# A change to a kernel

A Trainium2 kernel in raw Bass. Each change is traced through the code before it is run; then its result is given, and at the end why.

## The inputs

From the reference program:

~~~python
D_MODEL = 1024
BATCH = 1
SEQ = 256
DEPTH = 2
D_FF = 2816
NORM_EPS = 1e-6
NSA_HEADS = 8
NSA_KV_HEADS = 2
NSA_GROUP = NSA_HEADS // NSA_KV_HEADS
NSA_HEAD_DIM = 64
CMP_BLOCK = 32
CMP_STRIDE = 16
SEL_BLOCK = 64
SEL_TOPK = 16
WINDOW = 512
Q_BLOCK = 128
ROPE_THETA = 10000.0
FORCE_SCORE = 1e4
SSD_HEADS = 16
SSD_HEAD_DIM = 64
SSD_D_INNER = SSD_HEADS * SSD_HEAD_DIM
SSD_GROUPS = 2
SSD_STATE = 128
SSD_CONV = 4
SSD_CHUNK = 128
SSD_NORM_EPS = 1e-5
RWKV_HEAD_DIM = 64
RWKV_HEADS = D_MODEL // RWKV_HEAD_DIM
DECAY_LORA = 64
AAA_LORA = 64
GATE_LORA = 160
RWKV_GN_EPS = 64e-5
N_EVEN = (DEPTH + 1) // 2
N_ODD = DEPTH // 2
NSA_Q_W = NSA_HEADS * NSA_HEAD_DIM
NSA_KV_W = NSA_KV_HEADS * NSA_HEAD_DIM
SSD_XBC = SSD_D_INNER + 2 * SSD_GROUPS * SSD_STATE
IN_SPLITS = (NSA_Q_W, NSA_KV_W, NSA_KV_W, NSA_KV_W, NSA_KV_W, NSA_KV_W, NSA_KV_W,
             NSA_HEADS * 3, SSD_D_INNER, SSD_XBC, SSD_HEADS)
IN_WIDTH = sum(IN_SPLITS)
MIX_OUT_WIDTH = NSA_Q_W + SSD_D_INNER
def setup_inputs(seed=0):
    out = dict(first_inputs(seed))
    for name, value in second_inputs(seed + 1).items():
        if name != "x":
            out[name + "_2"] = value
    return out
def setup_inputs(seed=0):
    import zlib
    import numpy as np
    out = dict(_drawn_inputs(seed))
    spreads = {}
    factors = {'a_cmp_pe_k': 64.0,
     'a_cmp_pe_v': 8.0,
     'c_w1': 8.0,
     'c_w2': 8.0,
     'c_ln_b': 4.487,
     'gdn_norm_w_2': 64.0,
     'moe_group_b_2': 25.653,
     'moe_expert_b_2': 30.569}
    for name, (base, spread) in spreads.items():
        noise = np.random.default_rng([zlib.crc32(name.encode()), seed]).standard_normal(out[name].shape)
        drawn = base * np.exp(spread * noise) if base else spread * noise
        out[name] = __import__('jax').numpy.asarray(drawn.astype(out[name].dtype))
    for name, factor in factors.items():
        out[name] = (out[name] * factor).astype(out[name].dtype)
    return out
~~~

## The kernel

This version passes the check below. Parts that the changes do not touch are left out, as marked.

~~~python
from contextlib import ExitStack
import numpy as np
import concourse.bass as bass
import concourse.mybir as mybir
from concourse.alu_op_type import AluOpType as ALU
F32 = mybir.dt.float32
F32R = mybir.dt.float32r
ACT = mybir.ActivationFunctionType
AX = mybir.AxisListType.X
P = 128
D = 1024
T = 256
C = D // P
# ... lines 14 to 20 left out
FFN_BLOCKS = 2816 // FB
# ... lines 22 to 45 left out
def rows_slot(w):
    return w.reshape(2, P, D).transpose(1, 0, 2).reshape(P, SLOT)
def slot_of_expert():
    return [12 * (x // 4) + x % 4 + 1 + sum((2, 3)[:x // 4]) for x in range(N_EXP)]
def gain_slot(g):
    row = np.zeros((P, SLOT), np.float32)
    row[:, 0:D] = g
# ... lines 53 to 93 left out
def lay_out(a):
# ... lines 95 to 97 left out
    def by_columns(w):
        for n in range(0, w.shape[1], FB):
            slots.append(columns_slot(w[:, n:n + FB]))
# ... lines 101 to 108 left out
    for layer in range(2):
# ... lines 110 to 114 left out
        if layer == 0:
# ... lines 116 to 118 left out
            by_columns(xbc)
            by_columns(z)
            pair = [h for j in range(4) for h in (j, j + 4)]
            by_columns(np.concatenate([q[:, h * 64:h * 64 + 64] for h in pair], 1))
            by_columns(np.concatenate([kc, vc, ks, kw], 1))
            by_columns(np.concatenate([vs, vw], 1))
            for w1 in (a["a_cmp_w1_k"][0], a["a_cmp_w1_v"][0]):
                w1 = w1.reshape(32, 64, 64).transpose(1, 0, 2).reshape(64, SLOT)
                slots.append(np.concatenate([w1, w1], 0))
            wo = a["ab_w_out"][0]
            wo = np.concatenate([wo[h * 64:h * 64 + 64] for h in pair] + [wo[512:]], 0)
# ... lines 130 to 136 stand in the diff
            for n in ("k", "v"):
                pe = a[f"a_cmp_pe_{n}"][0].T
                pk.add(f"cmp_pe_{n}", np.concatenate([pe, pe], 0))
                pk.add(f"cmp_w2_{n}", a[f"a_cmp_w2_{n}"][0])
            for k in range(4):
                pk.features(f"ssd_conv{k}", a["b_conv_w"][0, k, 0])
            pk.features("ssd_conv_b", a["b_conv_b"][0])
            pk.rows("dt_bias", a["b_dt_bias"][0])
            pk.rows("a_log", a["b_a_log"][0])
            pk.features("d_skip", np.repeat(a["b_d_skip"][0], 64))
            pk.features("ssd_norm", a["b_norm_w"][0])
# ... lines 148 to 154 stand in the diff
            lora = np.zeros((P, 2, D), np.float32)
            lora[:64, 0], lora[:64, 1] = a["c_w2"][0], a["c_a2"][0]
# ... lines 157 to 166 stand in the diff
                pk.features(n, a[f"c_{n}"][0].reshape(-1))
        gated(a["ffn2_w_gate"][layer], a["ffn2_w_up"][layer], a["ffn2_w_down"][layer])
        slots.append(gain_slot(a["norm_gains"][layer, 5]))
    pk.features("c", a["c_2"][0])
    for i in range(2):
        pk.features(f"ada_b{i}", a["ada_b_2"][i])
        for n in range(4):
            pk.features(f"b{i}_norm{n}", a["norm_w_2"][i, n])
        if i == 0:
            for j in range(4):
                for part in range(3):
                    by_columns(a["conv_in_w_2"][0][:, part * D + j * FB:part * D + (j + 1) * FB])
# ... lines 179 to 181 left out
        else:
            turns = [m for j in range(C) for m in (16 + j, 24 + j)]
            by_columns(np.concatenate([a["gdn_in_w_2"][0][:, m * P:(m + 1) * P] for m in [*range(16), *turns]], axis=1))
# ... lines 185 to 203 left out
    x = a["x"][0].reshape(TT, P, D).transpose(1, 0, 2)
    return np.ascontiguousarray(x), slots, pk
class Signals:
    def __init__(self, nc, ctx):
# ... lines 208 to 210 left out
        self.engine, self.stage, self.real = None, "", False
# ... lines 212 to 233 left out
    def up(self, name, *key):
        if not self.real:
            assert self.engine_of.setdefault(name, self.engine) == self.engine, name
            self.used_in.setdefault(name, set()).add(self.stage)
# ... lines 238 to 240 left out
    def ge(self, name, *key):
        if not self.real:
            return None, 0
        return self.sems[name], self.values[name, key]
# ... lines 245 to 260 left out
    def take(self, e, key, *used_up, of=(4, 5, 6, 7)):
        b = of[self.turn % len(of)]
        self.turn += 1
        for signal in self.until.get(b, ()):
            e.wait_ge(*self.k.ge(*signal))
        self.until[b] = used_up
        self.place[key] = b
        return self.k.bank[b]
    def at(self, *key):
        return self.k.bank[self.place.get(key, 0)]
class Weights:
# ... lines 272 to 276 left out
    def load(self, loc, mem, *conditions):
# ... lines 278 to 282 left out
        self.where[i] = (loc, mem, 16 * self.loaded[loc])
        self.order.append((i, loc, mem, conditions))
    def extra(self, mems, n_slots, conditions):
        self.extra_end = self.to_use + n_slots
        for n, mem in enumerate(mems):
            self.load(RING + n, mem, *conditions)
    def dram(self, i):
        return i - sum(j < i for j in self.chosen)
    def take(self):
        self.to_use += 1
        return self.to_use - 1
    def mem(self, i):
        return self.where[i][1]
    def landed(self, i):
        return self.k.slot_in[self.where[i][0]], self.where[i][2]
    def done(self, i, *signals):
        loc, mem, _ = self.where[i]
        self.load(loc, mem, *signals)
class Kernel:
    def __init__(self, nc, x_in, w_in, pack_in, out, n_slots, at, first):
# ... lines 303 to 306 left out
        self.signals = Signals(nc, c)
        self.up, self.ge = self.signals.up, self.signals.ge
# ... lines 309 to 314 left out
        self.x, self.h, self.y = sb("x_sb", [P, TT, D]), sb("h_sb", [P, C, T]), sb("y_sb", [P, C, T])
# ... lines 316 to 326 left out
        self.modulation = Modulation(self)
# ... lines 328 to 343 left out
    def sync_program(self, e):
        e.dma_start(self.x[:, :, :], self.x_in).then_inc(self.x_in_done, 16)
        e.dma_start(self.pk[:, 0:self.first], self.pack_in[:, 0:self.first]).then_inc(self.first_in, 16)
        for i, loc, mem, conditions in self.weights.order:
            if i == 3:
                e.dma_start(self.pk[:, self.first:], self.pack_in[:, self.first:]).then_inc(self.params_in, 16)
            for stage in self.stages:
                if stage.sync_at == i:
                    stage.sync(e)
            for signal in conditions:
                e.wait_ge(*self.ge(*signal))
            if i in self.weights.chosen:
                stage, m = self.weights.chosen[i]
                e.dma_start(mem, stage.chosen_slot(e, m)).then_inc(self.slot_in[loc], 16)
            else:
                e.dma_start(mem, self.w_in[self.weights.dram(i)]).then_inc(self.slot_in[loc], 16)
        for stage in self.stages:
            if stage.sync_at == self.weights.n_slots:
                stage.sync(e)
        last = self.stages[-1].n
        for q in range(TT):
            for f in range(2):
                e.wait_ge(*self.ge("x_new", last, q, f))
                e.dma_start(self.out[:, q, f * 512:f * 512 + 512], self.x[:, q, f * 512:f * 512 + 512]).then_inc(self.output_out, 16)
        e.wait_ge(self.output_out, 16 * 2 * TT)
    def in_order(self):
        for stage in self.stages:
            self.signals.stage = type(stage).__name__
            yield stage
# ... lines 373 to 375 left out
    def tensor_program(self, e):
        self.first_inputs(e)
        for stage in self.in_order():
            stage.pe(e)
    def vector_program(self, e):
        self.first_inputs(e)
        self.stages[0].head_dve(e)
        for stage in self.in_order():
            stage.dve(e)
    def scalar_program(self, e):
        self.first_inputs(e)
        self.stages[0].head_act(e)
        for stage in self.in_order():
            stage.act(e)
    def pool_program(self, e):
        self.first_inputs(e)
        self.stages[0].early_pool(e)
        for stage in self.in_order():
            stage.pool(e)
    def programs(self, run):
        run("PE", self.tensor_program)
        run("DVE", self.vector_program)
# ... lines 398 to 400 left out
    def build(self):
        def count(engine, program):
            self.signals.engine = engine
            program(Counting())
        self.programs(count)
        self.signals.restart()
# ... lines 407 to 409 left out
        on = {"PE": block.tensor, "DVE": block.vector, "ACT": block.scalar, "POOL": block.gpsimd, "SP": block.sync}
        def emit(engine, program):
            self.signals.engine = engine
            on[engine](program)
# ... lines 414 to 419 left out
def row_half(w, n):
    return w[:, n * D:(n + 1) * D]
class Stage:
    sync_at = -1
    def __init__(self, k):
        self.k, self.n = k, len(k.stages)
        self.mem, self.on_pool = ExitStack(), set()
        self.gain_row = k.h_tok[:, 1, :]
        self.setup()
        self.mem.close()
        k.stages.append(self)
    def sb(self, name, shape, dtype=F32, stack=None):
        return (stack or self.mem).enter_context(self.k.nc.sbuf_tensor(f"{name}_{self.n}", shape, dtype))
# ... lines 433 to 463 left out
    def squares_act(self, e, q):
# ... lines 465 to 469 left out
        e.activation(k.x_dev[:, q:q + 1], k.x_sums[:, q:q + 1], ACT.Sqrt, scale=1.0 / D, bias=k.par("eps", 0, 1)).then_inc(*k.up("x_deviation", n, q))
# ... lines 471 to 474 left out
    def head_act(self, e):
# ... lines 476 to 483 left out
        e.activation(k.x_dev[:, 1:2], k.x_sums[:, 2:3], ACT.Sqrt, scale=1.0 / D, bias=k.x_part[:, 0:1]).then_inc(*k.up("x_deviation", n, 1))
# ... lines 485 to 488 left out
    def head_dve(self, e):
# ... lines 490 to 493 left out
        e.tensor_scalar(k.x_part[:, 0:1], k.x_sums[:, 1:2], 1.0 / D, NORM_EPS, ALU.mult, ALU.add).then_inc(*k.up("x_part", n))
# ... lines 495 to 501 left out
        cut = slice(f * 512, f * 512 + 512)
# ... lines 503 to 505 left out
    def sums_pe(self, e, key, squares, signals):
        k, w = self.k, squares[0].shape[-1]
        ps = k.banks.take(e, (self.n, key), ("deviation", self.n, key))
        for c, sq in enumerate(squares):
            if c == 0 or signals[c] != signals[c - 1]:
                e.wait_ge(*k.ge(*signals[c]))
# ... lines 512 to 561 left out
    def plan_gain(self):
        w = self.k.weights
        self.gain_at = w.take()
        self.gain_row = w.mem(self.gain_at)[:, 0:D]
        w.done(self.gain_at, ("x_new", self.n, 1, 1))
# ... lines 567 to 580 left out
    def back_act(self, e, scale=1.0):
        k, n = self.k, self.n
        s2 = 1.0 / (D * scale * scale)
# ... lines 584 to 594 left out
    def back_dve(self, e, gain_in, scale=1.0):
# ... lines 596 to 598 left out
        for q in range(TT):
            for f in range(2):
# ... lines 601 to 604 left out
                if f == 0:
                    e.tensor_scalar(k.y_part[:, q:q + 1], k.y_sums[:, b:b + 1], s2 / D, s2 * NORM_EPS, ALU.mult, ALU.add).then_inc(*k.up("out_part", n, q))
# ... lines 607 to 621 left out
    def product_buffers(self, stack, chunks=C, depth=3):
        self.x_r = self.sb(f"source_hi_lo{len(self.units)}", [P, 2, chunks, T], F32R, stack)
        self.w_r = self.sb(f"weight_hi_lo{len(self.units)}", [P, depth, 2, D], F32R, stack)
        self.depth, self.unit0 = depth, len(self.units)
    def plan_units(self, n_slots, half, on_pool=0):
        k = self.k
        for _ in range(n_slots):
            i = k.weights.take()
            for n in range(2):
                u = len(self.units)
                self.units.append((i, half(k.weights.mem(i), n), self.w_r[:, (u - self.unit0) % self.depth], u - self.depth if u - self.depth >= self.unit0 else None))
                if u - self.unit0 < on_pool:
                    self.on_pool.add(u)
            k.weights.done(i, self.lo_key(u), self.lo_key(u - 1))
# ... lines 636 to 641 left out
        i, src, w, before = self.units[u]
# ... lines 643 to 648 left out
        i, src, w, before = self.units[u]
# ... lines 650 to 661 left out
    def source_act(self, e, tag, src, signals, free=None, bias=None):
        k = self.k
        for c in range(len(signals)):
            if free is not None and c == 0:
                e.wait_ge(*k.ge(*free))
            if signals[c] is not None:
                e.wait_ge(*k.ge(*signals[c]))
# ... lines 669 to 718 left out
class Ffn(Stage):
# ... lines 720 to 723 left out
    def setup(self):
# ... lines 725 to 729 left out
        self.d_r = self.sb("down_hi_lo", [P, 2, 2, D], F32R)
# ... lines 731 to 747 left out
    def plan_gate_up(self, j):
        w, n, b = self.k.weights, self.n, j // 2
        if j % 2 == 0:
            taken = [w.take() for _ in range(3)]
            self.slots[b] = taken + [w.mem(i) for i in taken]
        else:
            for m in range(2):
                w.done(self.slots[b][m], self.lo_key("gate_up", j, m), self.lo_key("gate_up", j - 1, m))
    def plan_down(self, b, fc):
        if fc:
            self.k.weights.done(self.slots[b][2], self.lo_key("down", b, fc))
# ... lines 759 to 765 left out
    def down_parts(self, b, fc):
        return self.slots[b][5][:, fc * D:(fc + 1) * D], self.d_r[:, fc, 0, :], self.d_r[:, fc, 1, :]
# ... lines 768 to 843 left out
    def dve(self, e):
# ... lines 845 to 849 left out
        for b in range(FFN_BLOCKS):
# ... lines 851 to 857 left out
            last = b == FFN_BLOCKS - 1
            if not last:
# ... lines 860 to 863 left out
            for split in before if last else behind:
# ... lines 865 to 958 left out
class Conv(Stage):
    TAPS = 3
    def setup(self):
# ... lines 962 to 965 left out
        self.product_buffers(self.mem)
# ... lines 967 to 1057 left out
class Moe(Stage):
    QUADS = N_EXP // 4
    BUSIEST = 12
    UNITS = QUADS + 1
# ... lines 1062 to 1064 left out
    def setup(self):
# ... lines 1066 to 1080 left out
        self.h_tok = sb("h_tokens_hi_lo", [P, 2, TT, D], F32R)
# ... lines 1082 to 1088 left out
        self.out = sb("expert_out_hi_lo", [P, 2, D], F32R)
# ... lines 1090 to 1092 left out
        self.gain_row = self.hc[:, :, :].rearrange("p c s -> p (c s)")[:, 0:D]
# ... lines 1094 to 1113 left out
    def take_unit(self, p):
        w = self.k.weights
        slots = [w.take() for _ in range(3 * self.tiles(p))]
        self.expert_slots.append([(s, w.mem(s)) for s in slots])
    def unit_done(self, p, m):
        n, x = self.n, self.tiles(p)
        for i, _ in self.expert_slots[p][m * x:(m + 1) * x]:
            self.k.weights.done(i, (("packed_gate", n, p), ("packed_up", n, p), ("packed_down", n, p, 1))[m])
# ... lines 1122 to 1124 left out
    def shared_done(self, m, b):
        self.k.weights.done(self.shared_slots[b][m], (("shared_gate", "shared_up", "shared_down")[m], self.n, b))
# ... lines 1127 to 1248 left out
    def shared_gate_pe(self, e, b, fc):
        k, n = self.k, self.n
        i = self.shared_slots[b][0]
        wt = k.weights.mem(i)
# ... lines 1253 to 1260 left out
    def shared_up_pe(self, e, b):
        k, n = self.k, self.n
        i = self.shared_slots[b][1]
        wt = k.weights.mem(i)
# ... lines 1265 to 1270 left out
    def shared_down_pe(self, e, b):
        k, n = self.k, self.n
        i = self.shared_slots[b][2]
        wd = k.weights.mem(i)
        e.wait_ge(*k.weights.landed(i))
        e.wait_ge(*k.ge("shared_hidden", n, b, 1))
        for fc in range(2):
            for y in range(4):
                mm = e.matmul(k.bank[y][:, :], self.hid[:, fc, y // 2 * P:y // 2 * P + P], wd[:, fc * D + y % 2 * 512:fc * D + y % 2 * 512 + 512],
# ... lines 1280 to 1312 left out
    def busiest_dve(self, e):
# ... lines 1314 to 1317 left out
        done = lambda j: e.wait_ge(*k.ge("busiest", n, j))
# ... lines 1319 to 1321 left out
        done(0)
        e.tensor_reduce(key, spare, AX, ALU.max).then_inc(*up(1))
        done(1)
        e.tensor_tensor(isb, spare, key.to_broadcast([P, N_EXP]), ALU.is_equal).then_inc(*up(2))
        done(2)
        e.scalar_tensor_tensor(out=spare, in0=isb, scalar=-float(CAP), in1=self.counts[:, :], op0=ALU.mult, op1=ALU.add).then_inc(*up(3))
        done(3)
        e.tensor_reduce(less, spare, AX, ALU.max).then_inc(*up(4))
        done(4)
        e.tensor_scalar(self.flag, less, float(CAP), None, ALU.is_gt).then_inc(*k.up("flag", n))
        e.tensor_tensor(spare, isb, k.par("slot_of_expert"), ALU.mult).then_inc(*up(5))
        done(5)
        e.tensor_reduce(slot, spare, AX, ALU.add).then_inc(*up(6))
        done(6)
        for m in range(3):
            e.tensor_scalar(self.slot_no[:, m:m + 1], slot, float(self.first_slot + 4 * m), None, ALU.add).then_inc(*k.up("busiest_slot", n, m))
        for j, (of, value) in enumerate(((self.rank, self.busy_rank), (self.gates, self.busy_gate))):
            if j:
                e.wait_ge(*k.ge("gates", n, TT - 1))
                done(8)
            e.tensor_tensor(prod[:, :, :], of[:, :, :], by_token, ALU.mult).then_inc(*up(7 + 2 * j))
            done(7 + 2 * j)
            e.tensor_reduce(value[:, :, :], prod[:, :, :], AX, ALU.add).then_inc(*up(8 + 2 * j))
        done(8)
        e.tensor_scalar(self.busy_rank[:, :, 0], self.busy_rank[:, :, 0], -float(CAP), None, ALU.add).then_inc(*up(11))
        done(11)
        e.tensor_tensor(self.busy_sel[:, :, :], k.par("places").unsqueeze(1).to_broadcast([P, TT, CAP]), self.busy_rank[:, :, :].to_broadcast([P, TT, CAP]), ALU.is_equal).then_inc(*up(12))
        done(12)
        done(10)
# ... lines 1351 to 1482 left out
    def packed_down_pe(self, e, p, m):
# ... lines 1484 to 1487 left out
        for fc in range(2):
            for x in range(tiles):
# ... lines 1490 to 1493 left out
                mm = e.matmul(ps[x * CAP:(x + 1) * CAP, :], self.turned[:, at:at + CAP], wd[:, fc * D + m * 512:fc * D + (m + 1) * 512], start=fc == 0, stop=fc == 1)
# ... lines 1495 to 1505 left out
        cut = slice(m * 512, (m + 1) * 512)
# ... lines 1507 to 1509 left out
    def scatter_pe(self, e, p):
# ... lines 1511 to 1516 left out
        last = p == self.UNITS - 1
        for b in range(4):
            for part in range(2):
                mm = e.matmul(k.bank[b][:, :], self.scatter[0:r, b // 2 * P:b // 2 * P + P], self.out[0:r, part, b % 2 * 512:b % 2 * 512 + 512],
                              start=p == 0 and part == 0, stop=last and part == 1, skip_group_check=True)
            if last:
                mm.then_inc(*k.up("y_done", n, b))
        if not last:
# ... lines 1525 to 1612 left out
    def chosen_slot(self, e, m):
        k = self.k
        if not k.signals.real:
# ... lines 1616 to 1630 left out
    def overflow_pe(self, e, over):
        k, late = self.k, self.late_name
        with self.overflow_begin(e, over):
# ... lines 1634 to 1637 left out
            for x in range(N_EXP):
# ... lines 1639 to 1644 left out
                for fc in range(2):
# ... lines 1646 to 1651 left out
                    for b in range(4):
                        mm = e.matmul(k.bank[b][:, :], self.hid[:, fc, b // 2 * P:b // 2 * P + P], self.extra[:, 2, fc * D + b % 2 * 512:fc * D + b % 2 * 512 + 512],
# ... lines 1654 to 1742 left out
class ChunkInverse:
    def __init__(self, stage, levels, side):
        self.stage, self.k, self.levels, self.side = stage, stage.k, levels, side
        self.steps = 1 + 2 * (len(levels) - 1)
# ... lines 1747 to 1749 left out
    def key(self, *what):
        return (self.stage.n, self.tag, self.side, *what)
# ... lines 1752 to 1757 left out
    def pe(self, e, s):
# ... lines 1759 to 1766 left out
        l, last = (s + 1) // 2, (s + 1) // 2 == len(self.levels) - 1
# ... lines 1768 to 1779 left out
        if not last:
# ... lines 1781 to 1793 left out
    def dve(self, e, s):
# ... lines 1795 to 1802 left out
        elif s % 2 == 0:
            l, last = (s + 1) // 2, (s + 1) // 2 == len(self.levels) - 1
# ... lines 1805 to 1808 left out
            m = 4 if last else 8
            e.tensor_tensor(T_[:, 0:m, :], T_[:, 0:m, :], chunked(k.banks.at(*self.key("xt", l)), 0, m), ALU.add).then_inc(*k.up("inv_sum", *self.key(l)))
    def pool(self, e, s):
        k, b = self.k, self.buf
        if s % 2 == 0:
            l = s // 2 + 1
            if l >= len(self.levels):
                return
            if l == 1:
                e.wait_ge(*k.ge("inv_start", *self.key(1)))
            else:
                e.wait_ge(*k.ge("inv_nl_t", *self.key(l - 1)))
            e.tensor_tensor(b["nl"][:, :, :], self.nt, each(k.par(f"chunk_level{self.levels[l]}")), ALU.mult).then_inc(*k.up("inv_nl", *self.key(l)))
# ... lines 1822 to 1828 stand in the diff
        k = self.k
        for g in range(len(self.slots), len(self.slots) + groups):
            taken = [k.weights.take() for _ in range(4)]
            self.slots.append([(i, k.weights.mem(i)) for i in taken])
            for i in taken:
                k.weights.done(i, ("mod_product", g))
    def restart(self):
# ... lines 1836 to 1842 stand in the diff
            elif engine == "ACT":
                self.step_act(e, t // 4, t % 4)
            else:
                self.step_dve(e, t // 4, t % 4)
    def step_pe(self, e, g, s):
        k = self.k
        if s == 1 and g:
            self.columns_pe(e, g - 1)
        if g == self.GROUPS:
            return
        if s == 0:
            if g != 1:
                e.wait_ge(*(k.ge("mod_added", g - 2) if g else k.ge("silu_c")))
# ... lines 1856 to 1863 left out
    def columns_pe(self, e, g):
        k = self.k
        e.wait_ge(*k.ge("mod_row", g))
# ... lines 1867 to 1869 left out
    def step_act(self, e, g, s):
        k = self.k
        if s == 3 and g < self.GROUPS:
# ... lines 1873 to 1875 left out
            e.activation(k.mod_rows[:, g % 2, :], k.bank[2 + g % 2][:, 0:FB], ACT.Copy).then_inc(*k.up("mod_row", g))
    def step_dve(self, e, g, s):
        if s != 1 or g == 0:
            return
        k, (i, r) = self.k, divmod(g - 1, self.LAYER)
# ... lines 1881 to 1883 left out
        e.tensor_tensor(part(r), k.bank[2 + (g - 1) % 2][:, FB:FB + C], k.par(f"ada_b{i}")[:, r * C:(r + 1) * C], ALU.add).then_inc(*k.up("mod_added", g - 1))
        if r < self.LAYER - 1:
            return
        e.wait_ge(*k.ge("mod_added", g - 1))
# ... lines 1888 to 1890 left out
        e.tensor_tensor(gain[:, i, 3, :], part(5), k.par(f"b{i}_norm3"), ALU.mult).then_inc(*k.up("modulation", i))
class Rwkv(Stage):
    KAPPA = float(np.exp(-0.5))
    LEVELS = (1, 2, 4, 8, 16, 32)
    def setup(self):
# ... lines 1896 to 1903 left out
        k.modulation.plan(1)
# ... lines 1905 to 1907 left out
        self.hw, self.one_less = self.m0[:, 0:2, :], isb("one_less_ka", [P, C])
        self.less_mu = isb("one_less_mu", [P, C])
        self.product_buffers(inner, depth=3)
        self.x_r_in = self.x_r
        self.plan_units(4, column_half)
        s = [w.take() for _ in range(3)]
        self.lora = [(i, w.mem(i)) for i in s[:2]]
        w.done(s[0], ("lora_hidden", self.n, 1))
        w.done(s[1], ("lora_hidden", self.n, 3))
        self.lora.append((s[2], w.mem(s[2])))
# ... lines 1918 to 1923 stand in the diff
        self.nak, self.rbk, self.tok, self.lv, self.bufs = ([{}, {}] for _ in range(5))
        chunk_sb = lambda m, n: isb(m, [P, n, 4, 64])
        def masked(z):
            for par in range(2):
                self.nak[z][par] = chunk_sb(f"n_ak{z}{par}", 2)
        def tokens(z):
            for par in range(2):
                self.rbk[z][par] = chunk_sb(f"rb_rk{z}{par}", 2)
            for m in "BKV":
                self.tok[z][m] = isb(f"{m}_tokens{z}", [P, 4, P])
            self.lv[z] = chunk_sb(f"LakV{z}", 2)
        masked(0)
        tokens(0)
        for par in range(2):
            for m in ("nl", "x"):
                self.bufs[par][m] = isb(f"{m}{par}", [P, 4, 64])
        masked(1)
        tokens(1)
        for par in range(2):
            self.bufs[par]["T"] = chunk_sb(f"T{par}", 2)
        self.W, self.U = chunk_sb("W", 2), chunk_sb("U", 2)
        self.S, self.Stmp = [isb(f"state{i}", [P, 4, 64]) for i in range(2)], isb("state_sum", [P, 4, 64])
# ... lines 1946 to 1958 stand in the diff
    def mixed(self, x):
        return (self.m0, self.sg, self.a, self.k.y, self.r, self.v)[x]
    def mix_dve(self, e, x, c):
        k = self.k
        e.scalar_tensor_tensor(out=self.mixed(x)[:, c, :], in0=self.xx[:, c, :], scalar=k.par(f"mu{self.MU[x]}")[:, c:c + 1], in1=k.h[:, c, :],
                               op0=ALU.mult, op1=ALU.add).then_inc(*k.up("mixed", self.n, x, c))
    def first_mix_act(self, e, c):
        k, n = self.k, self.n
        if c < C:
            e.wait_ge(*k.ge(*self.h_key(c)))
# ... lines 1969 to 1992 left out
    def pe(self, e):
        k, n = self.k, self.n
        self.begin(e)
        self.norm_pe(e, lambda: k.modulation.fill(e, "PE", 1))
        k.modulation.fill(e, "PE", 3)
# ... lines 1998 to 2011 left out
        for h in range(2):
# ... lines 2013 to 2015 left out
            for c in range(C):
                ps = k.banks.take(e, (n, "lora", h, c), ("lora_sigmoid", n, h, c))
                e.matmul(ps[:, 0:T], w[0:64, h * D + c * P:h * D + (c + 1) * P], self.hw[0:64, h, :], start=True, stop=True).then_inc(*k.up("lora_out", n, h, c))
# ... lines 2019 to 2040 left out
    def gate_pe(self, e, m):
        k, n = self.k, self.n
        i, w = self.gate_w
        ps = k.banks.take(e, (n, "gate", m), ("gate_weighed", n, m, 1))
        e.wait_ge(*k.weights.landed(i))
        for x in range(2):
            c, o = 2 * m + x, ps[:, x * T:x * T + T]
            e.matmul(o, w[:, c * P:(c + 1) * P], self.g_hid[:, 0, :], start=True, stop=False)
            mm = e.matmul(o, w[0:32, D + c * P:D + (c + 1) * P], self.g_hid[0:32, 1, :], start=False, stop=True)
        mm.then_inc(*k.up("gate_out", n, m))
    def gate_dve(self, e, it, m):
# ... lines 2052 to 2054 left out
        e.wait_ge(*k.ge("gate_out", n, m))
# ... lines 2056 to 2145 left out
    def way_out_pe(self, e):
# ... lines 2147 to 2152 left out
        e.wait_ge(*k.ge("mod_added", k.modulation.GROUPS - 1))
# ... lines 2154 to 2190 left out
    def act(self, e):
# ... lines 2192 to 2199 left out
        k.modulation.fill(e, "ACT", 4)
# ... lines 2201 to 2254 left out
    def dve(self, e):
# ... lines 2256 to 2267 left out
        k.modulation.fill(e, "DVE", 4)
# ... lines 2269 to 2339 left out
    def pool(self, e):
# ... lines 2341 to 2344 left out
        for it in range(4):
            inv = [self.begin_inverse(par, it) for par in range(2)]
            for s in range(inv[0].steps):
# ... lines 2348 to 2355 left out
    def cut(self, it, i=None):
# ... lines 2357 to 2400 left out
            e.activation(self.lv[z][:, :, :, :].rearrange("p a m t -> p (a m) t"), chunked(k.banks.at(n, "lv", it), 0, 8), ACT.Copy).then_inc(*k.up("LakV", n, it))
    def ready_dve(self, e, it, piece):
        k, n, z = self.k, self.n, it % 2
        for name, mask in self.MASKED:
            if piece == name:
                e.wait_ge(*k.ge("masked_product", n, it, piece))
                for par in range(2):
                    out = (self.nak if piece == "A" else self.rbk)[z][par]
                    e.tensor_tensor(out[:, :, :, :].rearrange("p a m t -> p (a m) t"), chunked(k.banks.at(n, "masked", piece, it, par), 0, 8), each(k.par(mask), 8),
                                    ALU.mult).then_inc(*k.up("masked", n, it, par, piece))
# ... lines 2411 to 2417 stand in the diff
            for v in inv:
                v.pe(e, s)
            self.beside_pe(e, it, s)
        tok, feat = self.tok[z], [slice(0, 64), slice(64, 128)]
        R = lambda f, i, m: self.R_kept[f, m, 64 * i:64 * i + 64] if it == 3 else self.r[f, self.ch(it, m), self.cut(it, i)]
# ... lines 2423 to 2429 stand in the diff
                    e.matmul(y[feat[par], 64 * m:64 * m + 64], tok["V"][rows, m, feat[par]], self.rbk[z][par][rows, 1, m, :], start=m == 0, stop=False, skip_group_check=True)
            if j:
                ps = [k.banks.take(e, (n, "AS", it, i, par), ("W", n, it, i, par)) for par in range(2)]
                e.wait_ge(*k.ge("state", n, sg, j))
                for m in range(4):
                    for par in range(2):
                        mm = e.matmul(ps[par][rows, 64 * m:64 * m + 64], self.sg[feat[par], self.ch(it, m), self.cut(it, i)], s_now[feat[par], m, :], start=True, stop=True)
                mm.then_inc(*k.up("A_state", n, it, i))
            if j < 3:
                S = k.banks.take(e, (n, "S", it, i), ("state", n, sg, j + 1), of=(1 - i,))
# ... lines 2440 to 2444 left out
            for par, name in enumerate(("U_act", "U_dve")):
                ps = k.banks.take(e, (n, "U", it, i, par), (name, n, it, i))
                e.wait_ge(*(k.ge("W", n, it, i, par) if j else k.ge("LakV", n, it)))
                e.wait_ge(*k.ge(*inv[par].done()))
# ... lines 2449 to 2468 left out
            if j:
                e.wait_ge(*k.ge("y_state", n, it, i))
            for m in range(4):
                for par in range(2):
                    mm = e.matmul(y[feat[par], 64 * m:64 * m + 64], self.U[rows, par, m, :], self.rbk[z][par][rows, 0, m, :], start=False, stop=m == 3, skip_group_check=True)
            mm.then_inc(*k.up("y_product", n, it, i))
            if sg and i == 0:
                self.gate_pe(e, 2 * it - 4)
            for piece in self.ready(it, i, 2):
                self.ready_pe(e, it + 1, piece)
# ... lines 2479 to 2485 stand in the diff
            self.beside_act(e, it, s)
        if it == 3:
            for par in range(2):
                e.wait_ge(*k.ge("inv_products", *inv[par].key(len(self.LEVELS) - 1)))
            self.split_act(e, self.out0)
# ... lines 2491 to 2497 stand in the diff
            e.activation(self.U[rows, 0, :, :], chunked(k.banks.at(n, "U", it, i, 0)[rows, :]), ACT.Copy).then_inc(*k.up("U_act", n, it, i))
            for piece in self.ready(it, i, 1):
                self.ready_act(e, it + 1, piece)
            if it == 3 and i == 0:
                e.wait_ge(*k.ge("state_products", n, it, i))
                self.split_act(e, self.out0 + 2)
            elif it == 3:
                self.out_hi_act(e, 2)
            e.wait_ge(*k.ge("y_product", n, it, i))
            y = k.y[:, 4 * sg:4 * sg + 4, self.cut(it, i)]
            e.activation(y, chunked(k.banks.at(n, "y", it, i)), ACT.Copy).then_inc(*(k.up("y", n, it, 0) if i == 0 else k.up("y", n, it)))
            for piece in self.ready(it, i, 2):
                self.ready_act(e, it + 1, piece)
# ... lines 2511 to 2524 stand in the diff
                e.wait_ge(*k.ge("A_state", n, it, i))
                for par in range(2):
                    e.tensor_tensor(self.W[rows, par, :, :], self.lv[z][rows, par, :, :], chunked(k.banks.at(n, "AS", it, i, par)[rows, :]), ALU.add).then_inc(*k.up("W", n, it, i, par))
            for piece in self.ready(it, i, 0):
                self.ready_dve(e, it + 1, piece)
            e.wait_ge(*k.ge("U_product", n, it, i, 1))
            e.tensor_copy(self.U[rows, 1, :, :], chunked(k.banks.at(n, "U", it, i, 1)[rows, :])).then_inc(*k.up("U_dve", n, it, i))
            if j < 3:
                out, ps = s_next[:, :, :], chunked(k.banks.at(n, "S", it, i))
                decay = self.pend[:, 4 * sg:4 * sg + 4, j:j + 1].to_broadcast([P, 4, 64])
# ... lines 2535 to 2556 left out
class NsaSsd(Stage):
    TAPS, N_CMP, HEADS, DEEP = 4, 15, 16, 4
    SCALE = 64.0 ** -0.5
    def setup(self):
# ... lines 2561 to 2578 left out
        self.v_slot = (i, w.mem(i))
        w.done(i, ("v_product", self.n, TT - 1))
# ... lines 2581 to 2586 left out
        for m in range(2):
            i = w.take()
            self.cmp_slots.append((i, w.mem(i)))
            w.done(i, ("cmp_product", self.n, m))
        k.modulation.plan(6)
        self.cmp_hid, self.cmp_bias = a_sb("cmp_hidden", [64, 2, 2, nc_]), a_sb("cmp_bias", [64, 2])
        self.windows = a_sb("cmp_windows", [P, 2, 32, nc_ + 1])
        self.k_cmp, self.v_cmp = a_sb("k_cmp", [P, nc_]), a_sb("v_cmp", [nc_, P])
        self.p_buf, self.pT = a_sb("probs", [P, NB, 4, T]), a_sb("probs_T", [P, NB, 8, P])
        self.stat = a_sb("softmax_stats", [P, NB, 12])
        self.pc, self.pcT, self.pcs = a_sb("cmp_probs", [P, 8, nc_]), a_sb("cmp_probs_T", [nc_, 8, P]), a_sb("cmp_stats", [P, 3, 8])
        att.close()
        middle.close()
        self.out0 = len(self.units)
# ... lines 2601 to 2607 stand in the diff
        sb = self.sb
        self.dA, self.acs, self.dt_tmp = sb("dA", [P, TT, H]), sb("a_cumsum", [P, TT, H]), sb("dt_tmp", [P, TT, H])
        self.rate, self.dec = sb("a_rate", [P, H]), sb("decay_to_end", [P, H])
        self.xd, self.state = sb("x_dt", [P, TT, D]), sb("state_T", [P, 2, 512])
        self.seg, self.grow = sb("seg_T", [P, 3, 4, P]), sb("C_grown", [P, 3, 4, P])
        spare = k.y[:, :, :].rearrange("p c t -> p (c t)")
        self.xdd = spare[:, 0:D]
        self.b_tok = spare[:, D:D + 2 * P].rearrange("p (g n) -> p g n", g=2)
        self.cb = spare[:, D + 2 * P:D + 4 * P].rearrange("p (g n) -> p g n", g=2)
    ROPE = tuple(u for u in range(20, 28) if u != 25)
# ... lines 2618 to 2714 left out
    def compress_pe(self, e):
        k, n, nc_ = self.k, self.n, self.N_CMP
        for m in range(2):
# ... lines 2718 to 2728 left out
            k.modulation.fill(e, "PE", 2)
# ... lines 2730 to 2736 left out
    def compress_act(self, e):
        k, n, nc_ = self.k, self.n, self.N_CMP
        for m in range(2):
# ... lines 2740 to 2742 left out
            k.modulation.fill(e, "ACT", 2)
    def compress_dve(self, e):
        k, n, nc_ = self.k, self.n, self.N_CMP
        for m in range(2):
# ... lines 2747 to 2757 left out
            k.modulation.fill(e, "DVE", 2)
# ... lines 2759 to 2764 left out
    def cmp_scores_pe(self, e, q):
        k, n, nc_ = self.k, self.n, self.N_CMP
        tq = slice(q * P, (q + 1) * P)
        k.modulation.fill(e, "PE", 1 - q)
# ... lines 2769 to 2777 left out
        k.modulation.fill(e, "PE", 3 - q)
# ... lines 2779 to 2785 left out
    def cmp_scores_act(self, e, q):
# ... lines 2787 to 2789 left out
        k.modulation.fill(e, "ACT", 4 - 2 * q)
# ... lines 2791 to 2795 left out
    def cmp_scores_dve(self, e, q):
# ... lines 2797 to 2822 left out
        k.modulation.fill(e, "DVE", 4 - 2 * q)
# ... lines 2824 to 2904 left out
    def attention_pe(self, e):
        k = self.k
        self.compress_pe(e)
        for q in range(TT):
            self.cmp_scores_pe(e, q)
            for j, step in self.pair_steps(q):
                k.modulation.fill(e, "PE", self.BESIDE[q].get((j, step), 0))
                self.pair_pe(e, q, j, step)
    def attention_act(self, e):
        k = self.k
        self.compress_act(e)
        for q in range(TT):
            self.cmp_scores_act(e, q)
            for j, step in self.pair_steps(q):
                k.modulation.fill(e, "ACT", self.BESIDE[q].get((j, step), 0))
                self.pair_act(e, q, j, step)
    def attention_dve(self, e):
        k, n = self.k, self.n
        self.compress_dve(e)
        for q in range(TT):
            self.cmp_scores_dve(e, q)
            for j, step in self.pair_steps(q):
                k.modulation.fill(e, "DVE", self.BESIDE[q].get((j, step), 0))
# ... lines 2928 to 2930 left out
    def ssd_pe(self, e):
        k, n, H = self.k, self.n, self.HEADS
        k.modulation.fill(e, "PE", 4)
# ... lines 2934 to 2954 left out
        for x, step in self.four_steps():
            k.modulation.fill(e, "PE", int(step == 2 and x >= 4))
# ... lines 2957 to 2959 left out
        k.modulation.fill(e, "PE", 4)
# ... lines 2961 to 3034 left out
    def ssd_act(self, e):
# ... lines 3036 to 3041 left out
        k.modulation.fill(e, "ACT", 4)
# ... lines 3043 to 3050 left out
        for x, step in self.four_steps():
            k.modulation.fill(e, "ACT", int(step == 2 and x >= 4))
# ... lines 3053 to 3061 left out
        k.modulation.fill(e, "ACT", 4)
    def ssd_dve(self, e):
# ... lines 3064 to 3073 left out
        k.modulation.fill(e, "DVE", 4)
# ... lines 3075 to 3088 left out
        for x, step in self.four_steps():
            k.modulation.fill(e, "DVE", int(step == 2 and x >= 4))
# ... lines 3091 to 3094 left out
        for g in range(2):
            for c in (2 * g, 2 * g + 1):
                self.source_lo(e, "mix", self.mix, c)
            if g:
                k.modulation.fill(e, "DVE", 4)
# ... lines 3100 to 3107 left out
            s = x % 3
            e.wait_ge(*k.ge("seg_grown", n, x))
            e.tensor_tensor(self.grow[:, s, :, :], self.grow[:, s, :, :], four(self.xbc[:, 10 + g, P:2 * P]), ALU.mult).then_inc(*k.up("C_grown", n, x))
    def pe(self, e):
        k, n = self.k, self.n
        self.begin(e)
        self.norm_pe(e)
        self.x_r = self.x_r_in
        self.inputs_pe(e)
        self.attention_pe(e)
        self.ssd_pe(e)
        self.x_r = self.x_r_out
        e.wait_ge(*k.ge("attention_out", n, TT - 1))
        e.wait_ge(*k.ge("mod_row", 8))
        e.wait_ge(*k.ge("mod_added", 7))
        self.out_rows_pe(e, self.out0, "mix", 12)
    def act(self, e):
        k, n = self.k, self.n
        self.x_r = self.x_r_in
        self.norm_act(e, k.par("a0_gain2"), None, lambda c: self.source_hi(e, "h", k.h, c, self.h_key(c)))
        self.split_act(e, 1)
        self.inputs_act(e)
        self.attention_act(e)
        e.wait_ge(*k.ge("attended", n, TT - 1, 3))
        self.split_act(e, self.out0)
        self.split_act(e, self.out0 + 1)
        self.x_r = self.x_r_out
        self.ssd_act(e)
# ... lines 3136 to 3169 left out
class Delta(Stage):
# ... lines 3171 to 3174 left out
    def setup(self):
# ... lines 3176 to 3204 left out
        self.w_r = self.sb(f"weight_hi_lo{self.out0}", [P, 3, 2, D], F32R)
# ... lines 3206 to 3408 left out
    def steps(self):
# ... lines 3410 to 3427 left out
    def block_pe(self, e, hg, q, s):
# ... lines 3429 to 3473 left out
        elif s == 14:
            ps = k.banks.take(e, ("U_first", *key), ("U_ready", *key, 0))
            e.wait_ge(*k.ge("vb_less" if q else "vb", *key))
            e.wait_ge(*k.ge(*self.run(hg, q).done()))
# ... lines 3478 to 3719 left out
    def pe(self, e):
# ... lines 3721 to 3724 left out
        for q, hg, s in self.steps():
# ... lines 3726 to 3729 left out
    def act(self, e):
# ... lines 3731 to 3736 left out
        for q, hg, s in self.steps():
# ... lines 3738 to 3741 left out
    def dve(self, e):
# ... lines 3743 to 3748 left out
        for q, hg, s in self.steps():
# ... lines 3750 to 3756 left out
    def pool(self, e):
        k, n = self.k, self.n
        e.memset(self.raw[:, :, 0:self.TAPS - 1], 0.0).then_inc(*k.up("conv_zeros", n))
        for q, hg, s in self.steps():
            self.block_pool(e, hg, q, s)
        self.back_pool(e)
def program(nc, x_in, w_in, pack_in, out, n_slots, at, first):
    k = Kernel(nc, x_in, w_in, pack_in, out, n_slots, at, first)
    Ffn(k, "a0_gain0")
    NsaSsd(k)
# ... lines 3767 to 3775 left out
def kernel(**inputs):
# ... lines 3777 to 3789 left out
    return np.ascontiguousarray(got.transpose(1, 0, 2).reshape(1, T, D))
~~~

## The check

Each version is built for the chip and then run in the instruction-level simulator with its race detector on. The run must end, and the outputs must be finite and agree with the reference within bounds. A version can fail by a data race, a semaphore race, a deadlock, NaN or inf, wrong values, a read of memory that it has not written, or a refusal by the build. The simulator fills memory that was never written with NaN and refuses most reads of bytes that still belong to an earlier tile.

## Change 1, to the kernel above

~~~diff
--- before.py
+++ after.py
@@ -130,7 +130,6 @@
             ada = np.concatenate([a["ada_w_2"][i] for i in range(2)], 1)
             by_columns(ada[:, :6 * D])
             by_rows(wo[:FB])
-            by_columns(ada[:, 6 * D:9 * D])
             by_rows(wo[FB:])
             slots.append(gain_slot(a["norm_gains"][layer, 3]))
             pk.add("w_gl_dt", np.concatenate([gl, dt], 1).reshape(C, P, 40).transpose(1, 0, 2).reshape(P, C * 40))
@@ -148,7 +147,7 @@
         else:
             for n in range(6):
                 pk.features(f"mu{n}", a["c_mu"][0, n])
-            by_columns(a["ada_w_2"][1][:, 3 * D:4 * D])
+            by_columns(a["ada_w_2"][1][:, 0:D])
             by_columns(a["c_w_k"][0])
             by_columns(np.concatenate([a["c_w1"][0], a["c_a1"][0]], 1))
             by_columns(a["c_g1"][0])
@@ -157,10 +156,11 @@
             slots.append(lora.reshape(P, SLOT))
             for n in ("r", "v"):
                 by_columns(a[f"c_w_{n}"][0])
-            by_columns(a["ada_w_2"][1][:, 4 * D:])
+            by_columns(a["ada_w_2"][1][:, D:4 * D])
             lora = np.zeros((P, 2, D), np.float32)
             lora[:, 0], lora[:32, 1] = a["c_g2"][0][:P], a["c_g2"][0][P:]
             slots.append(lora.reshape(P, SLOT))
+            by_columns(a["ada_w_2"][1][:, 4 * D:])
             by_rows(a["c_w_o"][0])
             slots.append(gain_slot(a["norm_gains"][layer, 3]))
             for n in ("w0", "a0", "k_k", "k_a", "r_k", "ln_g", "ln_b"):
@@ -1822,7 +1822,7 @@
     def done(self):
         return ("inv_sum", *self.key(len(self.levels) - 1))
 class Modulation:
-    GROUPS, LAYER = 12, 6
+    GROUPS, FIRST, LAYER = 12, 6, 6
     def __init__(self, k):
         self.k, self.slots, self.written = k, [], {}
     def plan(self, groups):
@@ -1836,7 +1836,8 @@
         self.written = {}
     def fill(self, e, engine, steps):
         done = self.written.get(engine, 0)
-        self.written[engine] = min(done + steps, 4 * self.GROUPS + 2)
+        last = 4 * self.FIRST if self.k.signals.stage == "NsaSsd" else 4 * self.GROUPS + 2
+        self.written[engine] = min(done + steps, last)
         for t in range(done, self.written[engine]):
             if engine == "PE":
                 self.step_pe(e, t // 4, t % 4)
@@ -1918,6 +1919,9 @@
         w.done(s[2], ("lora_out", self.n, 1, C - 1))
         for _ in range(2):
             self.plan_units(4, column_half)
+        k.modulation.plan(3)
+        i = w.take()
+        self.gate_w = (i, w.mem(i))
         k.modulation.plan(2)
         inner.close()
         inner = ExitStack()
@@ -1946,13 +1950,11 @@
         self.R_kept = isb("R_kept", [P, 4, P])
         inner.close()
         self.inverses = [ChunkInverse(self, self.LEVELS, par) for par in range(2)]
-        i = w.take()
-        self.gate_w = (i, w.mem(i))
         self.out0 = len(self.units)
         self.w_r = self.sb(f"weight_hi_lo{self.out0}", [P, 3, 2, D], F32R)
         self.unit0 = self.out0
         self.plan_units(1, row_half)
-        w.done(i, ("gate_out", self.n, 2))
+        w.done(self.gate_w[0], ("gate_out", self.n, 2))
         self.plan_units(3, row_half)
         self.plan_gain()
     MU = (2, 1, 4, 5, 0, 3)
@@ -2411,7 +2413,7 @@
     def block_pe(self, e, it):
         k, n, sg, q, z = self.k, self.n, it // 2, it % 2, it % 2
         inv = [self.begin_inverse(par, it) for par in range(2)]
-        k.modulation.fill(e, "PE", 1)
+        k.modulation.fill(e, "PE", 2)
         if sg:
             self.gate_pe(e, 2 * it - 3)
         for s in range(inv[0].steps):
@@ -2423,7 +2425,7 @@
         for i in range(2):
             j, rows = 2 * q + i, feat[i]
             s_now = self.S[j % 2]
-            k.modulation.fill(e, "PE", 1)
+            k.modulation.fill(e, "PE", 2)
             y = k.banks.take(e, (n, "y", it, i), ("y", n, it, 0) if i == 0 else ("y", n, it), of=(i,))
             for m in range(4):
                 for par in range(2):
@@ -2479,7 +2481,7 @@
     def block_act(self, e, it):
         k, n, sg, q = self.k, self.n, it // 2, it % 2
         inv = [self.begin_inverse(par, it) for par in range(2)]
-        k.modulation.fill(e, "ACT", 1)
+        k.modulation.fill(e, "ACT", 2)
         for s in range(inv[0].steps):
             for v in inv:
                 v.act(e, s)
@@ -2491,7 +2493,7 @@
             self.split_act(e, self.out0 + 1)
         for i in range(2):
             rows = slice(64 * i, 64 * i + 64)
-            k.modulation.fill(e, "ACT", 1)
+            k.modulation.fill(e, "ACT", 2)
             for piece in self.ready(it, i, 0):
                 self.ready_act(e, it + 1, piece)
             e.wait_ge(*k.ge("U_product", n, it, i, 0))
@@ -2511,14 +2513,14 @@
     def block_dve(self, e, it):
         k, n, sg, q, z = self.k, self.n, it // 2, it % 2, it % 2
         inv = [self.begin_inverse(par, it) for par in range(2)]
-        k.modulation.fill(e, "DVE", 1)
+        k.modulation.fill(e, "DVE", 2)
         for s in range(inv[0].steps):
             for v in inv:
                 v.dve(e, s)
             self.beside_dve(e, it, s)
         for i in range(2):
             j, rows = 2 * q + i, slice(64 * i, 64 * i + 64)
-            k.modulation.fill(e, "DVE", 1)
+            k.modulation.fill(e, "DVE", 2)
             s_now, s_next = self.S[j % 2], self.S[(j + 1) % 2]
             if j:
                 e.wait_ge(*k.ge("LakV", n, it))
@@ -2601,7 +2603,6 @@
         self.product_buffers(self.mem, 12)
         self.x_r_out = self.x_r
         self.plan_units(1, row_half)
-        k.modulation.plan(3)
         self.plan_units(5, row_half)
         self.plan_gain()
         H = self.HEADS
~~~

### Trace

1. Hunks in diff order.
   - `lay_out`, layer 0: drops the slots of `ada[:, 6D:9D]` between `wo[:FB]` and `wo[FB:]`.
   - Layer 1: the first block becomes `ada_w_2[1][:, 0:D]`. After r and v comes `D:4D`, then the `c_g2` slot, then `4D:`.
   - `Modulation`: new constant `FIRST = 6`.
   - `fill`: caps an engine at `4 * FIRST` while the stage name is "NsaSsd", otherwise at 50.
   - `Rwkv.setup`: adds `plan(3)`, then takes the gate slot before `plan(2)`. The old take of that slot goes, and `done` now uses `self.gate_w[0]`.
   - `block_pe`, `block_act`, `block_dve`: every `fill(…, 1)` becomes `fill(…, 2)`. This touches banks 2 and 3, `mod_rows`, and the signals `mod_product`, `mod_row` and `mod_added`.
   - `NsaSsd.setup`: drops `plan(3)`.

2. Does the slot data match the order of takes? A group is D = 1024 columns. `plan` takes 4 slots per group, and `by_columns` cuts by FB. `FFN_BLOCKS = 2816 // FB` and the four `row_half` slots of a 1024-row matrix agree with FB = 256.
   - NsaSsd: `plan(6)` takes groups 0 to 5, which are `ada[:, :6D]`. Then 1 slot for `wo[:FB]` and 5 for `wo[FB:]`, 1536/256 = 6 in all.
   - Rwkv: `plan(1)` is group 6 = layer 1 columns 0:D. Then k (4 slots), three `s` slots, and two `plan_units(4)` for r and v.
   - Next `plan(3)` is groups 7, 8, 9 = D:4D, then the gate slot = `c_g2`, then `plan(2)` = 4D:6D, then `c_w_o`.
   - The two orders agree slot for slot, and the total is unchanged at 12 groups.

3. Does the held gate slot starve the ring? Its `done` now follows 8 modulation slots and 1 output slot. At most 1 + 4 = 5 slots are outstanding while a group is being planned. The value of `RING` and the initial loads are left out, so no failure can be read off here. `gate_w` is assigned before `self.gate_w[0]` is read, and `gate_pe` reads `i, w = self.gate_w` under the same name.

4. Do the steps add up? All 12 groups need 4·12 + 2 = 50 steps. After NsaSsd, each engine stands at no more than 24.
   - Rwkv on PE: `fill(e, "PE", 1)` in the norm callback, if it is called once, and `fill(…, 3)` give 4. ACT and DVE have a single `fill(…, 4)`.
   - The blocks give (2 + 2·2) · 4 = 24.
   - 24 + 4 + 24 = 52, capped at 50.
   The total is sufficient. Before the change it was 36 + 4 + 12 = 52, also capped at 50.

5. Which signals exist by the end of NsaSsd? Step t is group t // 4, sub-step t % 4, and the last permitted t is 23.
   - `step_act` with `s == 3`: t = 3 gives `mod_row` 0, t = 11 gives `mod_row` 2, and t = 23 gives `mod_row` 5.
   - `step_dve` with `s == 1`: t = 5 gives `mod_added` 0 and t = 21 gives `mod_added` 4. `mod_added` 5 belongs to t = 25.
   - Group 6 starts at t = 24, group 8's row is t = 35, and `mod_added` 7 is t = 33.
   The last three are all beyond the cap. Under the old code, `mod_row` 8 at t = 35 and `mod_added` 7 at t = 33 fell inside the 36 steps of the nine planned groups.

6. Does anything in NsaSsd still ask for those later signals? `NsaSsd.pe` is printed and the diff has no hunk in it. Between `ssd_pe` and `out_rows_pe` it has:
   `e.wait_ge(*k.ge("mod_row", 8))`
   `e.wait_ge(*k.ge("mod_added", 7))`
   They guarded the shared banks for group 8 at the old end of NsaSsd. In the emitting pass `ge` returns `self.sems[name], self.values[name, key]`. The counting pass still records key 8, because it is raised in Rwkv, so the lookup succeeds and the build need not refuse it.

7. Could the wait be met from another engine while PE stands there? `tensor_program` runs `for stage in self.in_order(): stage.pe(e)`, a single in-order program.
   - Group 8's products are t = 32 to 35 on PE. They are issued only by fills outside NsaSsd, and the printed ones are in `Rwkv.pe` and `block_pe`, behind this wait.
   - The only printed raise of `mod_row` 8 is the ACT copy `e.activation(k.mod_rows[:, g % 2, :], k.bank[2 + g % 2][:, 0:FB], ACT.Copy)` at t = 35. For ACT that is 24 + 4 + 8, the 8th step of the blocks.
   - To get there ACT must pass Rwkv's norm and block work, for example `U_product` and `y_product` waits in `block_act`. Those are PE increments issued after the stalled wait.
   - The wait lines inside `step_act` (1873 to 1875) are left out, but the result does not need them, since the waits in `block_act` already block ACT. By t = 35 ACT has passed `fill` at `it = 0` (t = 28, 29), `i = 0` (30, 31) and `i = 1` (32, 33), and it reaches 34 and 35 only at `it = 1`. That is behind `e.wait_ge(*k.ge("U_product", n, it, i, 0))` of `it = 0`.

8. Could the threshold be met by fewer groups? `mod_row` is raised once per group, in order, by one engine. The value recorded for key 8 follows the raises for 0 to 7, and only 0 to 5 can occur before PE passes. Even if the names shared a hardware semaphore, the missing increments lie behind PE's own wait. `mod_added` 7 has the same shape: DVE raises it at t = 33 in Rwkv's blocks.

9. Remaining places. `way_out_pe` waits for `mod_added` 11, raised at t = 49. PE reaches that step count in the last block, so it would be in order if reached. Groups 6 to 11 keep the `g % 2` alternation on banks 2 and 3, and `step_pe` waits for `mod_added` of g − 2 at each group's start. Rwkv's own block products stay off banks 2 and 3, because `take` defaults to banks 4 to 7 and the blocks pass `of=(i,)` or `of=(1 - i,)`. No new operand form or SBUF tensor appears.

10. Weighing. The layout, step totals and slot names hold together. The two unchanged waits in `NsaSsd.pe` are certain on every schedule: PE waits for a row whose products PE itself issues only in a later stage. With PE stopped, the attention stage's output product is never issued and every other engine runs dry behind it. An unseen ring limit could refuse the build first, but no printed line shows one. The forecast is a deadlock at `mod_row` 8.

Verdict before the run: it deadlocks (chance of passing: 3 in 100).

### Result

The version deadlocked.

~~~text
DeadlockException: Deadlock detected!
simulate(): machine quiescent with 20 timeline(s) still parked — deadlock:
  core 0 I-23315: parked on SemWait { wait: SyncWait { sync_type: semaphore, id: 188, ant_name: Some("weights_hi"), wait_mode: sem_ge_imm, wait_value: Some(98), wait_reg: None }, receive_overhead_ns: 7 }
  core 0 I-2663: parked on SemWait { wait: SyncWait { sync_type: semaphore, id: 203, ant_name: Some("mod_row"), wait_mode: sem_ge_imm, wait_value: Some(9), wait_reg: None }, receive_overhead_ns: 12 }
  core 0 I-28588: parked on SemWait { wait: SyncWait { sync_type: semaphore, id: 123, ant_name: Some("gate_up"), wait_mode: sem_ge_imm, wait_value: Some(51), wait_reg: None }, receive_overhead_ns: 8 }
[cut]
~~~

## Trying a fix

Steps 6 to 8 found it: `mod_row` at 9 is the unchanged wait for group 8 in `NsaSsd.pe`. The repair must guard the last groups under the new cap instead: row 5 empties bank 3, `mod_added` 4 empties bank 2. The shown `weights_hi` 98 and `gate_up` 51 likely follow.

~~~diff
--- before.py
+++ after.py
@@ -3120,6 +3120,6 @@
         self.x_r = self.x_r_out
         e.wait_ge(*k.ge("attention_out", n, TT - 1))
-        e.wait_ge(*k.ge("mod_row", 8))
-        e.wait_ge(*k.ge("mod_added", 7))
+        e.wait_ge(*k.ge("mod_row", k.modulation.FIRST - 1))
+        e.wait_ge(*k.ge("mod_added", k.modulation.FIRST - 2))
         self.out_rows_pe(e, self.out0, "mix", 12)
     def act(self, e):
~~~

ACT raises row 5 at t = 23 and DVE raises `mod_added` 4 at t = 21, both inside the cap of 24, so PE can proceed and banks 2 and 3 are still guarded. The columns of group 5 now follow at t = 25 in `Rwkv`. Risks are the left-out ring size and signal allocation: `modulation` 0 is now raised only in `Rwkv`. The denser block fills could also expose a wait cycle, but the printed orders and the 52 available steps favour a pass. Chance of passing: 80 in 100.

The patched version passed the check.

The run confirms that PE now gets past both waits and that nothing else in the changed program fails the check; the patched version was not run on a chip. The patch cures the fault and gives up no part of the change. That `out_rows_pe` needs banks 2 and 3 free rests on left-out lines. The two replaced lines were not tested apart. The printed wait in `way_out_pe` already follows `GROUPS`.

## Why change 1 failed

The rule, from the code: a wait in an engine's program needs increments that do not depend on that engine passing it. In the passing kernel, nine groups were planned by the end of NsaSsd and no cap held the fills below them. A chip would hang too: the Trainium skill's hang guide names unsatisfiable semaphore waits as a cause.

The trace in hindsight. The forecast was right, and steps 5 to 7 decided it. Step 8's once-per-group count holds too. Step 4's "Before the change it was 36 + 4 + 12 = 52" and step 5's "36 steps" rest on left-out `BESIDE` counts, since the old cap was 50. Step 6's "guarded the shared banks" is a guess about `out_rows_pe`, whose lines are left out. Step 3 left the ring limit open. The build did not refuse the kernel, and the patched version passes with the same slot plan, so that doubt is settled for this check.

To carry over. When interleaved work is moved to a later stage or capped in an earlier one, list every wait on its signals, above all those with a literal group number. Recompute whether the increments that each wait counts can still happen without the waiting engine first passing that wait.
